# Hybrid layer step: attention, two-direction state-space scan, gated branch merge, output projection

A Trainium2 kernel in Tile, and a series of changes to it. Each change is traced through the code, then its result is given.

The kernel normalises 640 tokens, projects them with weights and activations split into high and low F32R parts, and runs three branches whose gated products are summed into sixteen `merged[d]` tiles. `TE` does the matmuls into PSUM, `V`, `S` and `G` do the elementwise work, and DMAs move intermediate results through DRAM tiles. The pool `h` offers 34 one-slot tags of [128, 640] that successive phases reuse, while smaller rings such as `"gt"`, `"ost"` and `"acc"` turn over inside a phase. Branch jobs queued in `todo` are drained by `fill_br` inside the scan and the attention loop, so that their matmuls fill gaps there. Tile orders engines by the recorded reads and writes, and a tile gets its slot only when the earlier tile's accessors are done.

## The inputs

The reference program's inputs, by name, type and shape:

~~~text
x_prompt: float32 [1, 128, 2048]
x_sample: float32 [1, 512, 2048]
c: float32 [1, 2048]
cache_k: float32 [1, 1, 128, 16, 64]
cache_v: float32 [1, 1, 128, 16, 64]
state_ssm_fwd: float32 [1, 1, 16, 64, 128]
state_ssm_bwd: float32 [1, 1, 16, 64, 128]
c_ctx: float32 [2048]
w_mod: float32 [1, 2048, 6144]
b_mod: float32 [1, 6144]
g_pre: float32 [1, 2048]
g_post: float32 [1, 2048]
w_in: float32 [1, 2048, 16416]
rpb: float32 [1, 16, 15, 31]
conv_w: float32 [1, 2048, 3]
conv_b: float32 [1, 2048]
dt_bias: float32 [1, 2, 16]
a_log: float32 [1, 2, 16]
d_skip: float32 [1, 16]
g_ssm: float32 [1, 1024]
w_s: float32 [1, 8, 128, 128]
b_s: float32 [1, 8, 128]
g_sgu: float32 [1, 1024]
w_br_a: float32 [1, 1024, 2048]
w_br_b: float32 [1, 1024, 2048]
w_br_c: float32 [1, 1024, 2048]
w_out: float32 [1, 2048, 2048]
~~~

## The kernel

This version passes the check below. Parts that the changes do not touch are left out, as marked.

~~~python
from contextlib import ExitStack
import concourse.bass as bass
import concourse.tile as tile
from concourse import mybir
from concourse._compat import with_exitstack
F32 = mybir.dt.float32
F32R = mybir.dt.float32r
AF = mybir.ActivationFunctionType
ALU = mybir.AluOpType
PSUM = bass.MemoryType.PSUM
DRAM = bass.MemoryType.DRAM
P = 128
D = 2048
KD = 16
T = 640
NCH = 5
EPS = 1e-6
NEG = -1.0e30
HALF = 320
NF = 3
MG = (6, 8, 10, 12)
SCRATCH = 1024
PC_BMOD, PC_GPRE, PC_CB, PC_CW, PC_GSSM, PC_GSGU, PC_DSK, PC_DTB, PC_ALOG, PC_GPOST = 0, 48, 64, 80, 128, 136, 144, 152, 184, 216
PC_N = 232
NT_Q, NT_K, NT_V, NT_GA, NT_X, NT_B, NT_C, NT_Z, NT_U, NT_GC, NT_GM = 0, 8, 16, 24, 32, 40, 44, 48, 56, 64, 72
WS = (0, 8, 24, 32)
@with_exitstack
def hybrid_step(ctx: ExitStack, tc: tile.TileContext, a: dict, o: dict):
    nc = tc.nc
    V, S, G, TE = nc.vector, nc.scalar, nc.gpsimd, nc.tensor
    const = ctx.enter_context(tc.tile_pool(name="const", bufs=1))
    hp = ctx.enter_context(tc.tile_pool(name="h", bufs=1))
    wring = ctx.enter_context(tc.tile_pool(name="wring", bufs=3))
    dram = ctx.enter_context(tc.tile_pool(name="dram", bufs=1, space=DRAM))
    psum = {}
    r_dram = dram.tile([P, 8, T], F32, name="r_c")
    o_dram = {b: dram.tile([P, 8, T], F32, name=f"o_{b}") for b in "abc"}
    g_dram = dram.tile([3, KD, P, T], F32, name="g_gate")
    h_dram = dram.tile([P, KD, T], F32, name="h_d")
    m_dram = dram.tile([P, KD, T], F32, name="m_d")
    cv_dram = dram.tile([P, 16, T], F32, name="cv_d")
    kqv_dram = dram.tile([P, 24, T], F32, name="kqv_d")
    sl_dram = {b: dram.tile([P, 8, T], F32, name=f"sl_{b}") for b in "ab"}
    acum_d = dram.tile([2, 16, T], F32, name="acum_d")
    rstd_d = dram.tile([NCH, P], F32, name="rstd_d")
    gate_d = dram.tile([2, KD, P], F32, name="gate_d")
    cm = const.tile([P, 2, P], F32, name="cm")
    ident, ones = cm[:, 0, :], cm[:, 1, :]
    pc = const.tile([P, PC_N], F32, name="pc")
    mhalf = const.tile([P, NCH], F32, name="mhalf")
    V.memset(mhalf, -0.5)
    ssq = const.tile([P, T], F32, name="ssq")
    V.memset(ssq, 0.0)
    gp = ctx.enter_context(tc.tile_pool(name="gp", bufs=1))
    keep_s = ExitStack()
    keep = keep_s.enter_context(tc.tile_pool(name="keep", bufs=1))
    masks = keep.tile([P, 4, P], F32, name="masks")
    tri_f, tri_b, str_f, str_b = (masks[:, i, :] for i in range(4))
    sel = keep.tile([P, 2], F32, name="sel")
    dt = keep.tile([P, 2, NCH, 16], F32, name="dt")
    acum = keep.tile([P, 2, NCH, 16], F32, name="acum")
    cdec = keep.tile([P, 2, NCH, 16], F32, name="cdec")
    wst = keep.tile([P, 2, NCH, 16], F32, name="wst")
    cs = const.tile([P, KD, 32], F32, name="cs")
    gcol = const.tile([P, 2, KD], F32, name="gcol")
    cv_s = ExitStack()
    cvp = cv_s.enter_context(tc.tile_pool(name="cvp", bufs=1))
    def slot(i, dtype, nm):
        return hp.tile([P, T], dtype, tag=f"s{i}", name=nm)
    xT_n = [slot(k, F32, f"xn{k}") for k in range(KD)]
    h_hi = [slot(17 + k, F32R, f"hh{k}") for k in range(KD)]
    h_lo = [None] * KD
    MS = list(range(6, 14)) + list(range(25, 33))
    OS = list(range(17, 25)) + [16, 33] + list(range(6))
    def acc_tile():
        return psum["acc"].tile([P, 2, 512], F32, tag="acc", name="acc")
    turn = [0]
    def sm_tile(i=None):
        if i is None:
            i, turn[0] = turn[0], (turn[0] + 1) % 4
        return psum["sm"].tile([P, 512], F32, tag=f"sm{i}", name=f"sm{i}")
    def rsqrt(out, ss, scale):
        n = out.shape[1]
        V.tensor_scalar(out, ss, scale, EPS, op0=ALU.mult, op1=ALU.add)
        G.tensor_tensor(out, out, mhalf[:, :n], op=ALU.pow)
    def raw_tile():
        return wring.tile([P, 1024], F32, tag="wraw", name="wraw", bufs=5)
    def load_w(src, pool=None, tag="w", bufs=4, first=None, eng=V):
        nk, ncol = src.shape[1], src.shape[2]
        per = 512 // ncol
        raw = raw_tile()
        nc.sync.dma_start(out=raw[:, :nk * ncol].rearrange("p (k c) -> p k c", k=nk), in_=src)
        out = []
        for k0 in range(0, nk, per):
# ... lines 95 to 97 left out
            else:
                hi = (pool or wring).tile([P, 512], F32R, tag=tag + "h", name="whi", bufs=bufs)
                lo = (pool or wring).tile([P, 512], F32R, tag=tag + "l", name="wlo", bufs=bufs)
# ... lines 101 to 122 left out
    def parts(src, n):
        out = []
        for i in range(0, n * P, 512):
            hi = wring.tile([P, 512], F32R, tag="wh", name="whi", bufs=4)
            lo = wring.tile([P, 512], F32R, tag="wl", name="wlo", bufs=4)
            S.copy(hi, src[:, i:i + 512])
            V.tensor_sub(lo, src[:, i:i + 512], hi.bitcast(F32))
            out += [(hi[:, c:c + P], lo[:, c:c + P]) for c in range(0, 512, P)]
        return out
    def fetch(upto):
        while len(fetched) < min(upto, len(wseq)):
# ... lines 134 to 147 left out
            s1 = spool["s"].tile([P, n * P], F32, tag="s", name="s1")
            s2 = spool["s"].tile([P, n * P], F32, tag="s", name="s2")
# ... lines 150 to 161 left out
    def take(*job):
        assert wseq[used[0]] == job, (wseq[used[0]], job)
        fetch(used[0] + 2)
        ws = fetched[used[0]]
        fetched[used[0]] = None
        used[0] += 1
        return ws
    def plain(n, banks):
        ws = take("plain", n)
        for k, (wh, wl) in enumerate(ws):
            for w, x, first, last in ((wh, h_hi, k == 0, False), (wh, h_lo, False, False),
                                      (wl, h_hi, False, k == KD - 1)):
                for s in range(2):
                    TE.matmul(banks[s][:, :HALF], w, x[k][:, s * HALF:(s + 1) * HALF], start=first, stop=last)
# ... lines 176 to 204 left out
    def two_banks():
        return [psum["ab"].tile([P, 512], F32, tag=x, name="acc" + x) for x in "ab"]
    def two(t):
        return t.rearrange("p (s n) -> p s n", s=2)
    def wm_block(pool, src, ps, wbufs):
        n = src.shape[2]
        nk = 1024 // n
        for k0 in range(0, KD, nk):
            wm = pool.tile([P, nk, n], F32, tag="wm", name="wm", bufs=wbufs)
# ... lines 214 to 218 left out
        mrow = pool.tile([P, n], F32, tag="mrow", name="mrow")
        V.tensor_copy(mrow, ps[:, :n])
        return mrow
    dt_raw = cvp.tile([P, NCH, 32], F32, name="dt_raw")
    bt0 = cvp.tile([P, T], F32, tag="bt0", name="bt0")
    psx = ExitStack()
    ps0 = psx.enter_context(tc.tile_pool(name="ps0", bufs=1, space=PSUM))
    def ps_tile(tag, n=512):
        return ps0.tile([P, n], F32, tag=tag, name=tag)
    st = ExitStack()
    xp = st.enter_context(tc.tile_pool(name="xp", bufs=3))
    wmp = st.enter_context(tc.tile_pool(name="wm", bufs=2))
    nc.sync.dma_start(out=cs, in_=a["cT"])
    cth = wmp.tile([P, KD * 32], F32, tag="cth", name="cth", bufs=1)
# ... lines 233 to 236 left out
    for t in range(NCH):
        if t < 4:
            x = [slot(17 + 4 * t + i, F32, f"x{t}{i}")[:, :512] for i in range(4)]
        else:
            x = [gp.tile([P, T], F32, tag=g, name=f"x{g}")[:, :512] for g in ("raw", "sg", "c2")] + [slot(16, F32, "x3")[:, :512]]
        ss = xp.tile([P, 4], F32, tag="ss", name="ss")
        for i in range(4):
            nc.sync.dma_start(out=x[i], in_=(a["x_prompt"] if t == 0 else a["x_sample"][(t - 1) * P:t * P])[:, i * 512:(i + 1) * 512])
            sq = xp.tile([P, 512], F32, tag="sq", name="sq", bufs=2)
# ... lines 246 to 248 left out
        rs = xp.tile([P, 1], F32, tag="rs", name="rs")
# ... lines 250 to 265 left out
    def v_block(k, ts):
        wh, wl = vw[k]
        for t in ts:
            tk = slice(t * P, (t + 1) * P)
            TE.matmul(v_ps[t], h_hi[k][:, tk], wh, start=(k == 0), stop=False)
            TE.matmul(v_ps[t], h_hi[k][:, tk], wl, start=False, stop=False)
            TE.matmul(v_ps[t], h_lo[k][:, tk], wh, start=False, stop=(k == KD - 1))
    mrow = {}
    for k in range(KD + 2):
# ... lines 275 to 281 left out
        if 1 <= k <= KD:
# ... lines 283 to 286 left out
            mc = wmp.tile([P, 2, 2], F32, tag="mc", name="mc")
# ... lines 288 to 306 left out
    with ExitStack() as ph:
        vcp = ph.enter_context(tc.tile_pool(name="vc", bufs=1))
        vc = vcp.tile([P, NCH, 1024], F32, name="vc")
# ... lines 310 to 314 left out
        psum["sm"] = ctx.enter_context(tc.tile_pool(name="sm", bufs=1, space=PSUM))
        psab = ExitStack()
        psum["ab"] = psab.enter_context(tc.tile_pool(name="ab", bufs=2, space=PSUM))
# ... lines 318 to 333 left out
        with ExitStack() as st:
            sg = st.enter_context(tc.tile_pool(name="sgu", bufs=2))
            sg1 = st.enter_context(tc.tile_pool(name="sgu1", bufs=1))
            ws_t = sg1.tile([P, 8, P], F32, name="ws_t")
            nc.sync.dma_start(out=ws_t, in_=a["w_s"])
            bs_h = sg1.tile([P, 8, P], F32, name="bs_h")
            nc.sync.dma_start(out=bs_h, in_=a["b_s"].unsqueeze(0).to_broadcast([P, 8, P]))
            for t in range(NCH):
                st6 = sg.tile([P, 2, 6], F32, tag="st6", name="st6")
                for i in range(2):
                    V.bn_stats(out=st6[:, i, :], in_=vc[:, t, i * 512:(i + 1) * 512])
                mv = sg.tile([P, 2], F32, tag="mv", name="mv")
                V.bn_aggr(out=mv, in_=st6)
                rs = sg.tile([P, 1], F32, tag="rs", name="rs")
                rsqrt(rs, mv[:, 1:2], 1.0)
                V.tensor_scalar(vc[:, t, :], vc[:, t, :], mv[:, 0:1], rs, op0=ALU.subtract, op1=ALU.mult)
            for g in range(8):
# ... lines 351 to 354 left out
                vs = sg.tile([P, T], F32, tag="vs", name="vs")
# ... lines 356 to 363 left out
        with ExitStack() as st:
            sb = st.enter_context(tc.tile_pool(name="dtp", bufs=1))
            NS = 160
            dta = sb.tile([P, 2, NCH, 16], F32, name="dta")
            scr = sb.tile([P, 1824], F32, name="scr")
            def fl(t):
                return t.rearrange("p a c h -> p (a c h)")
# ... lines 371 to 415 left out
    tp = cv_s.enter_context(tc.tile_pool(name="tp", bufs=1))
    spool["s"] = cv_s.enter_context(tc.tile_pool(name="sring", bufs=2))
    def tslot(i, dtype, nm):
        return tp.tile([P, T], dtype, tag=f"t{i}", name=nm)
    H1, H2 = slice(0, HALF), slice(HALF, T)
    cwh = cvp.tile([P, 64], F32, name="cwh")
    V.tensor_scalar_mul(cwh, pc[:, PC_CB:PC_CB + 64], 0.5)
    xpad = cvp.tile([P, 644], F32, tag="xpad", name="xpad")
    V.memset(xpad, 0.0)
    def halves(t):
        return [t[:, H1], t[:, H2]]
    def post_conv(t, x):
# ... lines 428 to 431 left out
        y = cvp.tile([P, 642], F32, tag="cvy", name="cvy")
# ... lines 433 to 436 left out
        r = gp.tile([P, 642], F32, tag="raw", name="cv")
# ... lines 438 to 441 left out
    def load_raw(i):
        t = gp.tile([P, T], F32, tag="raw", name="raw")
        nc.sync.dma_start(out=t, in_=r_dram[:, i, :])
        return t
    def silu_of(x):
        sg = gp.tile([P, T], F32, tag="sg", name="sg")
        for h in range(2):
            hs = (H1, H2)[h]
            S.activation(sg[:, hs], x[h], AF.Sigmoid)
            V.tensor_tensor(sg[:, hs], sg[:, hs], x[h], op=ALU.mult)
        return sg
    def post_c(g, u, gc):
        t = load_raw(g)
        for h in range(2):
            hs = (H1, H2)[h]
            V.tensor_tensor(t[:, hs], t[:, hs], u[h], op=ALU.mult)
        G.tensor_tensor(t, t, silu_of(gc), op=ALU.mult)
        nc.sync.dma_start(out=o_dram["c"][:, g, :], in_=t)
    def post_silu(br, i, x):
        nc.sync.dma_start(out=sl_dram[br][:, i, :], in_=silu_of(x))
    def post_gate(b, d, x):
        sg = gp.tile([P, T], F32, tag="sg", name="sg")
        for h in range(2):
            S.activation(sg[:, (H1, H2)[h]], x[h], AF.Sigmoid)
        nc.sync.dma_start(out=g_dram[b, d], in_=sg)
    def post_kqv(i, x):
        scale = 0.125 if i >= 16 else 1.0
        t = gp.tile([P, T], F32, tag="sg" if i % 2 else "raw", name="kqv")
        lt = t[:, P:].rearrange("p (d r c) -> p r d c", d=8, r=8)
        S.activation(t[:, :P], x[0][:, :P], AF.Copy, scale=scale)
        S.activation(lt[:, 0:3], x[0][:, P:].rearrange("p (r d c) -> p r d c", r=3, d=8), AF.Copy, scale=scale)
        S.activation(lt[:, 3:8], x[1].rearrange("p (r d c) -> p r d c", r=5, d=8), AF.Copy, scale=scale)
        nc.sync.dma_start(out=kqv_dram[:, i, :], in_=t)
    def post(n, x):
        if n < NT_GA:
            i = n - NT_Q
            post_kqv((i + 16) % 24, x)
        elif n < NT_X:
            post_silu("a", n - NT_GA, x)
        elif n < NT_Z:
            post_conv(n - NT_X, x)
        elif n < NT_U:
            post_silu("b", n - NT_Z, x)
        else:
            post_gate((n - NT_GM) // KD, (n - NT_GM) % KD, x)
    t12 = [(tslot(2 * k, F32R, f"t12h{k}"), tslot(2 * k + 1, F32R, f"t12l{k}")) for k in range(8)]
    t4 = [(tslot(16 + 2 * k, F32R, f"t4h{k}"), tslot(17 + 2 * k, F32R, f"t4l{k}")) for k in range(4)]
    def split_to(dst, src, eng=V):
        hi, lo = dst
        S.copy(hi, src)
        eng.tensor_tensor(lo, src, hi.bitcast(F32), op=ALU.subtract)
    def tmp_g(i):
        return gp.tile([P, HALF], F32, tag=f"u{i}", name=f"u{i}")
    def make_t(k):
# ... lines 496 to 500 left out
        else:
            sa = gp.tile([P, T], F32, tag="c2", name="ta")
            nc.sync.dma_start(out=sa, in_=h_dram[:, k, :])
            b21, b22 = [gp.tile([P, HALF], F32, tag=x, name=x) for x in (("u0", "u1"), ("u2", "c1"))[k // 2 % 2]]
# ... lines 505 to 514 left out
    def make_t3(k):
        sa = slot((14, 15)[k // 2 % 2], F32, "tc") if k % 2 else gp.tile([P, T], F32, tag="c2", name="tc")
        b12, b22 = sa[:, H1], sa[:, H2]
        nc.sync.dma_start(out=b12, in_=h_dram[:, k, H2])
        nc.sync.dma_start(out=b22, in_=h_dram[:, k + 8, H2])
        V.tensor_tensor(b22, b22, b12, op=ALU.subtract)
        split_to((h_hi[k][:, H2], h_lo[k][:, H2]), b22)
# ... lines 522 to 527 left out
    for i, (n, g) in enumerate(fill):
        banks = two_banks()
        plain(n, banks)
        hv = [b[:, :HALF] for b in banks]
        if i % 2 == 0:
            u = hv
# ... lines 534 to 540 left out
    HB = {1: [(h_hi[k][:, H1], h_lo[k][:, H1]) for k in ks],
# ... lines 542 to 547 left out
    def out_g():
        c2 = gp.tile([P, T], F32, tag="c2", name="c2")
        return gp.tile([P, HALF], F32, tag="c1", name="c1"), c2[:, H1], c2[:, H2]
# ... lines 551 to 555 left out
    for n, job in enumerate(rest):
        if n == len(rest) - 1:
            for k, tag in enumerate(("cvy", "bt0", "xpad")):
                oc[k] = cvp.tile([P, 644 if tag == "xpad" else T], F32, tag=tag, name="oc")[:, :T]
# ... lines 560 to 563 left out
    branch = {}
    branch["c"] = [(slot(OS[2 * k], F32R, f"oh{k}"), slot(OS[2 * k + 1], F32R, f"ol{k}")) for k in range(8)]
    for k in range(8):
        if k >= 3:
            tag = ("cvy", "bt0", "xpad")[k % 3]
            oc[k] = cvp.tile([P, 644 if tag == "xpad" else T], F32, tag=tag, name="oc")[:, :T]
# ... lines 570 to 573 left out
    psum["acc"] = ctx.enter_context(tc.tile_pool(name="acc", bufs=2, space=PSUM))
    merged = [None] * KD
    p2s = ExitStack()
    p2 = p2s.enter_context(tc.tile_pool(name="p2", bufs=1))
    def operands(br, load):
        out = []
        for k in range(8):
            hl = (slot(OS[2 * k], F32R, f"oh{k}"), slot(OS[2 * k + 1], F32R, f"ol{k}"))
            split_to(hl, load(k))
            out.append(hl)
        branch[br] = out
    def o_tile(br, k):
        t = p2.tile([P, T], F32, tag="ost", name="ost", bufs=3)
        nc.sync.dma_start(out=t, in_=o_dram[br][:, k, :])
        return t
    def gate_ring(name):
        return p2.tile([P, T], F32, tag="gt", name=name, bufs=2)
    def br_tile(b, d):
        gt = gate_ring("gt")
        nc.sync.dma_start(out=gt, in_=g_dram[b, d])
        ws = take("br", b, d)
        ac = acc_tile()
        for k, ((wh, wl), (oh, ol)) in enumerate(zip(ws, branch["abc"[b]])):
            for w, x, first, last in ((wh, oh, k == 0, False), (wh, ol, False, False), (wl, oh, False, k == 7)):
                for s in range(2):
                    TE.matmul(ac[:, s, :HALF], w, x[:, s * HALF:(s + 1) * HALF], start=first, stop=last)
        V.tensor_tensor(two(gt), two(gt), ac[:, :, :HALF], op=ALU.mult)
        if b == 2:
            nc.sync.dma_start(out=m_dram[:, d, :], in_=gt)
            return
        if b == 1:
            merged[d] = slot(MS[d], F32, f"m{d}")
            nc.sync.dma_start(out=merged[d], in_=m_dram[:, d, :])
        G.tensor_tensor(merged[d], merged[d], gt, op=ALU.add)
    todo = []
    def fill_br(n):
        for _ in range(min(n, len(todo))):
            br_tile(*todo.pop(0))
    todo += [(2, d) for d in range(KD)]
    with ExitStack() as ph:
        sb = ph.enter_context(tc.tile_pool(name="ssd", bufs=1))
        s2 = ph.enter_context(tc.tile_pool(name="ssd2", bufs=2))
        def conv_tile(t, r):
            nc.sync.dma_start(out=r, in_=cv_dram[:, t, :])
            return r
        def to_tok(src, r):
            ac = acc_tile()
            for c in range(NCH):
                dst = ac[:, 0, :P] if c == 0 else ac[:, 1, (c - 1) * P:c * P]
                TE.transpose(dst, src[:, c * P:(c + 1) * P], ident)
            V.tensor_copy(r[:, 0, :], ac[:, 0, :P])
            S.copy(r[:, 1:, :], ac[:, 1, :].rearrange("p (c q) -> p c q", c=4))
            return r
        def chunks(t):
            return t.rearrange("p (c q) -> p c q", c=NCH)
        def by_head(t):
            return t.rearrange("p (c e q) -> p c e q", c=NCH, e=2)
        for g in range(4):
            Bt = conv_tile(8 + g, slot(14, F32, "Bt"))
            b_tok = to_tok(Bt, slot(15, F32, "btok").rearrange("p (c q) -> p c q", c=NCH))
            Ct = conv_tile(12 + g, s2.tile([P, T], F32, tag="Ct", name="Ct"))
            cbm = [s2.tile([P, NCH, P], F32, tag=f"cb{d}", name=f"cb{d}") for d in range(2)]
            ac = acc_tile()
            c1, c2 = ac[:, 0, :], ac[:, 1, :]
            for c in range(NCH):
                sl = slice(c * P, (c + 1) * P)
                dst = c1[:, :P] if c == 0 else c2[:, (c - 1) * P:c * P]
                TE.matmul(dst, Bt[:, sl], Ct[:, sl], start=True, stop=True)
            for d, m in enumerate((tri_f, tri_b)):
                V.tensor_tensor(cbm[d][:, 0, :], c1[:, :P], m, op=ALU.mult)
                V.tensor_tensor(cbm[d][:, 1:, :], c2.rearrange("p (c q) -> p c q", c=4),
                                m.unsqueeze(1).to_broadcast([P, 4, P]), op=ALU.mult)
            for hpair in range(2):
                t = 2 * g + hpair
                hs = slice(2 * t, 2 * t + 2)
                xT = conv_tile(t, s2.tile([P, T], F32, tag="xT", name="xT"))
                x_tok = to_tok(xT, s2.tile([P, NCH, P], F32, tag="xtok", name="xtok"))
                xd = [slot(MS[2 * (t % 2) + d], F32, f"xd{d}") for d in range(2)]
                xw = [slot(MS[4 + 2 * (t % 2) + d], F32, f"xw{d}") for d in range(2)]
                for dst, w in ((xw, wst), (xd, dt)):
                    for d in range(2):
                        G.tensor_tensor(by_head(dst[d]), x_tok.rearrange("p c (e q) -> p c e q", e=2),
                                        w[:, d, :, hs].unsqueeze(3).to_broadcast([P, NCH, 2, 64]), op=ALU.mult)
                As, Ms = [], []
                for e in range(2):
                    h = 2 * t + e
                    A = sb.tile([P, 2, T], F32, tag=f"A{h % 4}", name="A")
                    nc.sync.dma_start(out=A, in_=acum_d[:, h, :].unsqueeze(0).to_broadcast([P, 2, T]))
                    E = [slot(MS[8 + 2 * (h % 4) + d], F32, f"E{d}") for d in range(2)]
                    for d in range(2):
                        for c in range(NCH):
                            S.activation(E[d][:, c * P:(c + 1) * P], A[:, d, c * P:(c + 1) * P], AF.Relu,
                                         bias=acum[:, d, c, h:h + 1], scale=-1.0)
                    for d in range(2):
                        S.activation(E[d], E[d], AF.Exp, scale=-1.0)
                        V.tensor_tensor(chunks(E[d]), chunks(E[d]), cbm[d], op=ALU.mult)
                    S.activation(A[:, :, P:], A[:, :, P:], AF.Exp)
# ... lines 671 to 674 left out
                for d in range(2):
                    hd = sb.tile([P, 4, P], F32, tag=f"hst{d}", name=f"hst{d}")
                    order = (1, 2, 3, 4) if d == 0 else (4, 3, 2, 1)
                    nc.sync.dma_start(out=hd[:, order[0] - 1, :], in_=a["state_f" if d == 0 else "state_b"][:, t * P:(t + 1) * P])
                    sp = sm_tile(d)
                    xc = chunks(xw[d])
                    for i, c in enumerate(order[:3]):
                        TE.matmul(sp[:, i * P:(i + 1) * P], b_tok[:, c, :], xc[:, c, :], start=True, stop=True)
                    TE.matmul(sp[:, 384:512], xc[:, 0, :], b_tok[:, 0, :], start=True, stop=True)
                    for i in range(3):
                        c, cn = order[i], order[i + 1]
                        for e in range(2):
                            es = slice(64 * e, 64 * e + 64)
                            V.scalar_tensor_tensor(out=hd[:, cn - 1, es], in0=hd[:, c - 1, es],
                                                   scalar=cdec[:, d, c, 2 * t + e:2 * t + e + 1],
                                                   in1=sp[:, i * P + 64 * e:i * P + 64 * e + 64],
                                                   op0=ALU.mult, op1=ALU.add)
                    so = s2.tile([P, P], F32, tag="so", name="so")
                    S.copy(so, sp[:, 384:512])
                    nc.scalar.dma_start(out=o["new_state_fwd" if d == 0 else "new_state_bwd"][t * P:(t + 1) * P, :], in_=so)
                    hst.append(hd)
                yp, ys = sm_tile(2), sm_tile(3)
                for c in range(NCH):
                    for d in range(2):
                        for e in range(2):
                            es = slice(64 * e, 64 * e + 64)
                            dst = yp[es, :P] if c == 0 else ys[es, (c - 1) * P:c * P]
                            TE.matmul(dst, chunks(xd[d])[:, c, es], Ms[e][d][:, c * P:(c + 1) * P], start=(d == 0),
                                      stop=(c == 0 and d == 1), tile_position=(0, 64 * e))
                    if c:
# ... lines 705 to 707 left out
                                TE.matmul(ys[es, (c - 1) * P:c * P], hst[d][:, c - 1, es],
                                          As[e][:, d, c * P:(c + 1) * P], start=False, stop=(d == 1),
                                          tile_position=(0, 64 * e))
                fill_br(2 if t < 7 else 0)
                dsk = pc[:, PC_DSK + t:PC_DSK + t + 1]
                y2 = gp.tile([P, T], F32, tag=("raw", "sg")[t % 2], name="y2")
                V.scalar_tensor_tensor(out=y2[:, :P], in0=xT[:, :P], scalar=dsk, in1=yp[:, :P],
                                       op0=ALU.mult, op1=ALU.add)
                V.scalar_tensor_tensor(out=y2[:, P:], in0=xT[:, P:], scalar=dsk, in1=ys,
                                       op0=ALU.mult, op1=ALU.add)
                zs = gate_ring("zs")
                nc.sync.dma_start(out=zs, in_=sl_dram["b"][:, t, :])
                G.tensor_tensor(y2, y2, zs, op=ALU.mult)
                nc.sync.dma_start(out=o_dram["b"][:, t, :], in_=y2)
                S.activation(zs, y2, AF.Square)
                G.tensor_tensor(ssq, ssq, zs, op=ALU.add)
        ps = sm_tile()
        for c in range(NCH):
            TE.matmul(ps[:, 2 * c:2 * c + 2], ssq[:, c * P:(c + 1) * P], ones[:, :2], start=True, stop=True)
        rcol = const.tile([P, NCH], F32, name="rcol")
        rsqrt(rcol, ps[:, 0:2 * NCH].rearrange("p (c two) -> p c two", two=2)[:, :, 0], 1.0 / 1024)
        ps = sm_tile()
        TE.transpose(ps[:NCH, :P], rcol, ident)
        rrow = gp.tile([NCH, P], F32, tag="c1", name="rrow")
        V.tensor_copy(rrow, ps[:NCH, :P])
        nc.sync.dma_start(out=rstd_d, in_=rrow)
        nc.sync.dma_start(out=ssq, in_=rstd_d.rearrange("c p -> (c p)").unsqueeze(0).to_broadcast([P, T]))
        fill_br(KD)
    def o_norm(k):
        t = o_tile("b", k)
        V.scalar_tensor_tensor(out=t, in0=t, scalar=pc[:, PC_GSSM + k:PC_GSSM + k + 1], in1=ssq,
                               op0=ALU.mult, op1=ALU.mult)
        return t
    operands("b", o_norm)
    todo += [(1, d) for d in range(KD)]
    with ExitStack() as ph:
        at = ph.enter_context(tc.tile_pool(name="att", bufs=2))
        a1 = ph.enter_context(tc.tile_pool(name="att1", bufs=1))
        cv = a1.tile([P, 1024], F32, name="cv")
        nc.sync.dma_start(out=cv, in_=a["cache_v"])
        kc = a1.tile([P, 8, P], F32, name="kc")
        nc.sync.dma_start(out=kc, in_=a["cache_k"])
        def softmax(s, n, mx):
            nm = at.tile([P, 1], F32, tag="nm", name="nm", bufs=4)
            V.tensor_scalar_mul(nm, mx, -1.0)
            sm = at.tile([P, 1], F32, tag="sum", name="sum", bufs=4)
            S.activation(s, s, AF.Exp, bias=nm, accum_out=sm)
            rc = at.tile([P, 1], F32, tag="rc", name="rc", bufs=4)
            V.reciprocal(rc, sm)
            S.activation(s, s, AF.Copy, scale=rc)
        def kqv(i, tag):
            t = at.tile([P, T], F32, tag=tag, name=tag)
            nc.sync.dma_start(out=t, in_=kqv_dram[:, i, :])
            return t
        def loc(t, col, n):
            return t[:, P + 8 * col:P + 8 * (col + n)]
        for j in range(8):
            bj = at.tile([P, 2, 3, 384], F32, tag="bias", name="bias")
# ... lines 766 to 770 left out
            ko = at.tile([P, P], F32, tag="ko", name="ko")
# ... lines 772 to 774 left out
            vk = at.tile([P, 8, P], F32, tag="vk", name="vk")
            for half in range(2):
                ps = sm_tile(3)
                for i in range(4):
                    n = 4 * half + i
                    src = vT[:, :P] if n == 0 else loc(vT, 8 * (n - 1), 16)
                    TE.transpose(ps[:, i * P:(i + 1) * P], src, ident)
                (S.copy if half else V.tensor_copy)(vk[:, 4 * half:4 * half + 4, :], ps.rearrange("p (k c) -> p k c", k=4))
            nc.sync.dma_start(out=o["new_cache_v"][:, cs_], in_=vk[:, 0, :])
            qT = kqv(16 + j, "qT")
            fill_br(2)
            oT = slot(15, F32, "oT") if j % 2 else gp.tile([P, T], F32, tag="raw", name="oT")
            pts = at.tile([P, 2, 384], F32, tag="pt", name="pt")
            qk = [sm_tile(0), sm_tile(3)]
            for e in range(2):
                es = slice(64 * e, 64 * e + 64)
                TE.matmul(qk[e][:, :P], qT[es, :P], kT[es, :P], start=True, stop=True)
            for e in range(2):
                mx = at.tile([P, 1], F32, tag="mx", name="mx", bufs=4)
                V.reduce_max(mx, qk[e][:, :P], axis=mybir.AxisListType.X)
                s = at.tile([P, 384], F32, tag="s", name="s", bufs=4)
# ... lines 796 to 801 left out
            for e in range(2):
                es = slice(64 * e, 64 * e + 64)
                TE.matmul(op[es, :P], vk[:, 0, es], pts[:, e, :P], start=True, stop=True, tile_position=(0, 64 * e))
            V.tensor_copy(oT[:, :P], op[:, :P])
            op = sm_tile(2)
            for b in range(4):
                ws = WS[b]
                pts = at.tile([P, 2, 384], F32, tag="pt", name="pt")
                qk = [sm_tile(0), sm_tile(3)]
                for i in range(2):
                    for e in range(2):
                        es = slice(64 * e, 64 * e + 64)
                        qb = loc(qT, 16 * b, 16)[es]
                        if i == 0:
                            TE.matmul(qk[e][:, :256], qb, loc(kT, ws, 32)[es], start=True, stop=True)
                        else:
                            TE.matmul(qk[e][:, 256:384], qb, kc[es, j, :], start=True, stop=True)
                for e in range(2):
                    s = at.tile([P, 384], F32, tag="s", name="s", bufs=4)
                    mx = at.tile([P, 1], F32, tag="mx", name="mx", bufs=4)
                    V.tensor_tensor_reduce(out=s, in0=qk[e][:, :384], in1=bj[:, e, (0, 1, 1, 2)[b], :], scale=1.0,
                                           scalar=-3.0e38, op0=ALU.add, op1=ALU.max, accum_out=mx)
                    softmax(s, 384, mx)
                    ps = sm_tile(1)
# ... lines 826 to 834 left out
            V.tensor_copy(oT[:, P:].rearrange("p (r d c) -> p d r c", r=8, d=8),
                          op.rearrange("p (d r c) -> p d r c", d=8, r=8))
            ga = gate_ring("gas")
            nc.sync.dma_start(out=ga, in_=sl_dram["a"][:, j, :])
            G.tensor_tensor(oT, oT, ga, op=ALU.mult)
            nc.sync.dma_start(out=o_dram["a"][:, j, :], in_=oT)
    pas = ExitStack()
    pa = pas.enter_context(tc.tile_pool(name="pa", bufs=1))
    branch["a"] = []
    for k in range(8):
        t = pa.tile([P, T], F32, name=f"oa{k}")
        nc.sync.dma_start(out=t, in_=o_dram["a"][:, k, :])
        branch["a"].append((pa.tile([P, T], F32R, name=f"oah{k}"), pa.tile([P, T], F32R, name=f"oal{k}")))
        split_to(branch["a"][k], t)
    fill_br(KD)
    m_hi, m_lo = [None] * KD, [None] * KD
    for d in range(KD):
        br_tile(0, d)
        if d < 8:
            m_hi[d], m_lo[d] = slot(OS[2 * d], F32R, f"mh{d}"), slot(OS[2 * d + 1], F32R, f"ml{d}")
            split_to((m_hi[d], m_lo[d]), merged[d], G if d in MG else V)
    pas.close()
    p2s.close()
    keep_s.close()
    tp = ctx.enter_context(tc.tile_pool(name="tp2", bufs=1))
    for d in range(8, KD):
        m_hi[d], m_lo[d] = tslot(24 + 2 * (d - 8), F32R, f"mh{d}"), tslot(25 + 2 * (d - 8), F32R, f"ml{d}")
        split_to((m_hi[d], m_lo[d]), merged[d], G if d in MG else V)
    yp = ctx.enter_context(tc.tile_pool(name="y", bufs=1))
    ya = {}
    ssy = [yp.tile([P, 4], F32, name=f"ssy{t}") for t in range(NCH)]
    def x_rows(t):
        return a["x_prompt"] if t == 0 else a["x_sample"][(t - 1) * P:t * P]
    xr = []
    for t in range(3):
        if t < 2:
            pieces = [tslot(16 + 4 * t + m, F32, f"xr{t}{m}") for m in range(4)]
        else:
            pieces = [gp.tile([P, T], F32, tag=g, name=f"xr{g}") for g in ("raw", "sg", "c2")]
            pieces.append(slot(14, F32, "xr3"))
        xr.append([p_[:, :512] for p_ in pieces])
        for m in range(4):
            nc.sync.dma_start(out=xr[t][m], in_=x_rows(t)[:, m * 512:(m + 1) * 512])
    gps = {}
    def mod_gate():
        done = None
        for j in range(9):
            if j < 8:
                ga = yp.tile([P, 2, 256], F32, tag="ga", name="ga", bufs=2)
            for k in range(KD if j < 8 else 0):
                if k % 4 == 0:
                    wm = yp.tile([P, 4, 256], F32, tag="gx", name="wm", bufs=2)
                    nc.sync.dma_start(out=wm, in_=a["w_mg"][j, :, k:k + 4, :])
                for g in range(2):
                    if k == 0:
                        V.tensor_scalar_mul(ga[:, g, :], wm[:, 0, :], cs[:, 0, g:g + 1])
                    else:
                        V.scalar_tensor_tensor(out=ga[:, g, :], in0=wm[:, k % 4, :], scalar=cs[:, k, g:g + 1], in1=ga[:, g, :],
                                               op0=ALU.mult, op1=ALU.add)
                yield
            if done is not None:
                ps = gps["bank"][:, 8 * j:8 * j + 8]
                for g in range(2):
                    for m in range(2):
                        TE.matmul(ps[:, 4 * g + 2 * m:4 * g + 2 * m + 2], done[:, g, m * P:(m + 1) * P], ones[:, :2], start=True, stop=True)
                V.tensor_copy(gcol[:, :, 2 * j - 2:2 * j], ps.rearrange("p (g m two) -> p g m two", g=2, m=2)[:, :, :, 0])
            done = ga
    def gate_rows():
        V.tensor_tensor(gcol, gcol, pc[:, PC_BMOD + 32:PC_BMOD + 48].unsqueeze(1).to_broadcast([P, 2, KD]), op=ALU.add)
        V.tensor_tensor(gcol, gcol, pc[:, PC_GPOST:PC_GPOST + 16].unsqueeze(1).to_broadcast([P, 2, KD]), op=ALU.mult)
        ps = gps["bank"][:, P:2 * P]
        TE.transpose(ps[:32, :], gcol.rearrange("p g n -> p (g n)"), ident)
        grow = gp.tile([P, HALF], F32, tag="c1", name="grow")[:32, :P]
        V.tensor_copy(grow, ps[:32, :])
        nc.sync.dma_start(out=gate_d.rearrange("g n p -> (g n) p"), in_=grow)
        for n in range(4):
            gb = yp.tile([P, 2, 512], F32, tag="gx", name="gb", bufs=2)
            nc.sync.dma_start(out=gb, in_=gate_d.rearrange("g n p -> g (n p)")[:, n * 512:(n + 1) * 512].unsqueeze(0).to_broadcast([P, 2, 512]))
            for t in range(NCH if n < 3 else 0):
                V.tensor_tensor(ya[t, n], ya[t, n], gb[:, min(t, 1), :], op=ALU.mult)
        return gb
    mg = mod_gate()
    fin = []
    for n in range(4):
        ac = acc_tile()
        v_ps = [sm_tile(i) for i in range(4)] + [ac[:, 0, :]]
        gps["bank"] = ac[:, 1, :]
        if n == 3:
            for _ in mg:
                pass
            gb = gate_rows()
        def mm(k, t, wh, wl):
            tk = slice(t * P, (t + 1) * P)
            TE.matmul(v_ps[t], m_hi[k][:, tk], wh, start=(k == 0), stop=False)
            TE.matmul(v_ps[t], m_hi[k][:, tk], wl, start=False, stop=False)
            TE.matmul(v_ps[t], m_lo[k][:, tk], wh, start=False, stop=(k == KD - 1))
        last = []
        for k0, nk in ([(0, 1)] + [(k, 2) for k in range(1, KD - 1, 2)] + [(KD - 1, 1)] if n == 3 else [(k, 2) for k in range(0, KD, 2)]):
            first = None
            if n == 3 and k0 == KD - 5:
                first = [[yp.tile([P, 512], F32R, name=f"{x}{i}_last", tag=f"{x}{i}_last") for x in "hl"] for i in range(2)]
# ... lines 936 to 941 left out
            for _ in range(6):
                next(mg, None)
        if n == 3:
            for t in (3, 4):
# ... lines 946 to 949 left out
        for t in range(NCH):
            for k, wh, wl in last:
                mm(k, t, wh, wl)
            i = n * NCH + t
            ya[t, n] = slot(MS[i], F32, f"y{i}")[:, :512] if n < 3 else v_ps[t]
            S.activation(ssq[:, :512], v_ps[t], AF.Square, accum_out=ssy[t][:, n:n + 1])
            if n < 3:
                V.tensor_copy(ya[t, n], v_ps[t])
                continue
            V.tensor_tensor(ya[t, n], v_ps[t], gb[:, min(t, 1), :], op=ALU.mult)
            rs = yp.tile([P, 1], F32, name=f"rs{t}")
            V.reduce_sum(rs, ssy[t], axis=mybir.AxisListType.X)
            rsqrt(rs, rs, 1.0 / D)
            fin.append(rs)
            for f in {0: (), NCH - 1: (t - 1, t)}.get(t, (t - 1,)):
                dst = o["y_prompt"] if f == 0 else o["y_sample"][(f - 1) * P:f * P]
                for m in range(4):
                    if m == 1 or f < 3 and m == 2:
                        S.activation(ya[f, m], ya[f, m], AF.Copy, scale=fin[f])
                        G.tensor_tensor(xr[f][m], ya[f, m], xr[f][m], op=ALU.add)
                    else:
                        V.scalar_tensor_tensor(out=xr[f][m], in0=ya[f, m], scalar=fin[f], in1=xr[f][m],
# ... lines 972 to 1033 left out
_OUTS = [("y_prompt", (128, 2048), (1, 128, 2048)), ("y_sample", (512, 2048), (1, 512, 2048)),
         ("new_cache_k", (128, 1024), (1, 1, 128, 16, 64)), ("new_cache_v", (128, 1024), (1, 1, 128, 16, 64)),
         ("new_state_fwd", (1024, 128), (1, 1, 16, 64, 128)), ("new_state_bwd", (1024, 128), (1, 1, 16, 64, 128))]
def kernel(**inputs):
# ... lines 1038 to 1041 left out
    for name, v in _layout(inputs).items():
        arrays[f"in_{name}"] = v
        a[name] = nc.dram_tensor(f"in_{name}", v.shape, F32, kind="ExternalInput").ap()
    for name, shape, _ in _OUTS:
        o[name] = nc.dram_tensor(f"out_{name}", shape, F32, kind="ExternalOutput").ap()
# ... lines 1047 to 1051 left out
~~~

## The check

Each version is built for the chip and then run in the instruction-level simulator with its race detector on. The run must end, and the outputs must be finite and agree with the reference within bounds. A version can fail by a data race (a PSUM bank conflict among them), a semaphore race, a deadlock, NaN or inf, wrong values, a read of memory that it has not written, or a refusal by the build. The simulator fills memory that was never written with NaN and refuses most reads of bytes that still belong to an earlier tile. Tile gives a tile its slot at its first write; tiles of one tag take their slots in the order in which the code first writes them, while other ready work may be reordered; a deadlock over slots is found when the kernel is built.

## Change 1, to the kernel above

~~~diff
--- before.py
+++ after.py
@@ -877,28 +877,27 @@
             nc.sync.dma_start(out=xr[t][m], in_=x_rows(t)[:, m * 512:(m + 1) * 512])
     gps = {}
     def mod_gate():
-        done = None
-        for j in range(9):
-            if j < 8:
-                ga = yp.tile([P, 2, 256], F32, tag="ga", name="ga", bufs=2)
-            for k in range(KD if j < 8 else 0):
-                if k % 4 == 0:
-                    wm = yp.tile([P, 4, 256], F32, tag="gx", name="wm", bufs=2)
-                    nc.sync.dma_start(out=wm, in_=a["w_mg"][j, :, k:k + 4, :])
-                for g in range(2):
-                    if k == 0:
-                        V.tensor_scalar_mul(ga[:, g, :], wm[:, 0, :], cs[:, 0, g:g + 1])
-                    else:
-                        V.scalar_tensor_tensor(out=ga[:, g, :], in0=wm[:, k % 4, :], scalar=cs[:, k, g:g + 1], in1=ga[:, g, :],
-                                               op0=ALU.mult, op1=ALU.add)
+        for j in range(8):
+            ga = yp.tile([P, 2, 256], F32, tag="ga", name="ga")
+            for k in range(KD):
+                if k % 2 == 0:
+                    wm = yp.tile([P, 2, 256], F32, tag="wm", name="wm", bufs=2)
+                    nc.sync.dma_start(out=wm, in_=a["w_mg"][j, :, k:k + 2, :])
+                w0 = wm[:, k % 2, :]
+                if k == 0:
+                    V.tensor_scalar_mul(ga[:, 0, :], w0, cs[:, 0, 0:1])
+                    S.activation(ga[:, 1, :], w0, AF.Copy, scale=cs[:, 0, 1:2])
+                else:
+                    V.scalar_tensor_tensor(out=ga[:, 0, :], in0=w0, scalar=cs[:, k, 0:1], in1=ga[:, 0, :],
+                                           op0=ALU.mult, op1=ALU.add)
+                    S.activation(w0, w0, AF.Copy, scale=cs[:, k, 1:2])
+                    G.tensor_tensor(ga[:, 1, :], ga[:, 1, :], w0, op=ALU.add)
                 yield
-            if done is not None:
-                ps = gps["bank"][:, 8 * j:8 * j + 8]
-                for g in range(2):
-                    for m in range(2):
-                        TE.matmul(ps[:, 4 * g + 2 * m:4 * g + 2 * m + 2], done[:, g, m * P:(m + 1) * P], ones[:, :2], start=True, stop=True)
-                V.tensor_copy(gcol[:, :, 2 * j - 2:2 * j], ps.rearrange("p (g m two) -> p g m two", g=2, m=2)[:, :, :, 0])
-            done = ga
+            ps = gps["bank"][:, 8 * j:8 * j + 8]
+            for g in range(2):
+                for m in range(2):
+                    TE.matmul(ps[:, 4 * g + 2 * m:4 * g + 2 * m + 2], ga[:, g, m * P:(m + 1) * P], ones[:, :2], start=True, stop=True)
+            V.tensor_copy(gcol[:, :, 2 * j:2 * j + 2], ps.rearrange("p (g m two) -> p g m two", g=2, m=2)[:, :, :, 0])
     def gate_rows():
         V.tensor_tensor(gcol, gcol, pc[:, PC_BMOD + 32:PC_BMOD + 48].unsqueeze(1).to_broadcast([P, 2, KD]), op=ALU.add)
         V.tensor_tensor(gcol, gcol, pc[:, PC_GPOST:PC_GPOST + 16].unsqueeze(1).to_broadcast([P, 2, KD]), op=ALU.mult)
@@ -908,7 +907,7 @@
         V.tensor_copy(grow, ps[:32, :])
         nc.sync.dma_start(out=gate_d.rearrange("g n p -> (g n) p"), in_=grow)
         for n in range(4):
-            gb = yp.tile([P, 2, 512], F32, tag="gx", name="gb", bufs=2)
+            gb = yp.tile([P, 2, 512], F32, tag="gb", name="gb", bufs=2)
             nc.sync.dma_start(out=gb, in_=gate_d.rearrange("g n p -> g (n p)")[:, n * 512:(n + 1) * 512].unsqueeze(0).to_broadcast([P, 2, 512]))
             for t in range(NCH if n < 3 else 0):
                 V.tensor_tensor(ya[t, n], ya[t, n], gb[:, min(t, 1), :], op=ALU.mult)
~~~

`mod_gate` splits each step between `V` and an `S`/`G` pair that scales `w0` in place, keeps `ga` in one slot, projects it at the end of the same `j`, and gives `wm` and `gb` separate tags. Two things are to be checked: whether `V` reads `w0` before `S.activation` overwrites it, and whether `ga` is rewritten only after the matmuls into `gps["bank"]` have read it.

For k of 1 or more the printed order is `V.scalar_tensor_tensor` reading `w0`, then `S.activation(w0, w0, AF.Copy, scale=cs[:, k, 1:2])`, then the `G.tensor_tensor` that adds `w0` into `ga[:, 1, :]`. Tile records V's read, holds S's write behind it, and holds G's read behind S. At k = 0 both engines only read `w0`, and even and odd k use separate halves of `wm`. V therefore always reads unscaled weights.

`ga` has one slot in `yp`. Each j yields 16 times, and its four matmuls and the copy into `gcol` stand before the next `ga` tile. That tile's first write waits for all accessors of the old one, the matmuls included, and those need nothing from j + 1.

The projections use columns 0 to 63 of `gps["bank"]`; `gate_rows` uses 128 to 255. Each matmul is a complete group in bank 1 of `ac`. The Trainium skill's page "PSUM — Partial Sum Buffer" says a starting matmul clears flags only in its own bank, so `v_ps[4]` in bank 0 keeps its sum.

Verdict: it passes the check.

Result: the version passed the check.

## Change 2, on top of change 1

~~~diff
--- before.py
+++ after.py
@@ -37,7 +37,6 @@
     o_dram = {b: dram.tile([P, 8, T], F32, name=f"o_{b}") for b in "abc"}
     g_dram = dram.tile([3, KD, P, T], F32, name="g_gate")
     h_dram = dram.tile([P, KD, T], F32, name="h_d")
-    m_dram = dram.tile([P, KD, T], F32, name="m_d")
     cv_dram = dram.tile([P, 16, T], F32, name="cv_d")
     kqv_dram = dram.tile([P, 24, T], F32, name="kqv_d")
     sl_dram = {b: dram.tile([P, 8, T], F32, name=f"sl_{b}") for b in "ab"}
@@ -583,11 +582,11 @@
             out.append(hl)
         branch[br] = out
     def o_tile(br, k):
-        t = p2.tile([P, T], F32, tag="ost", name="ost", bufs=3)
+        t = (gp if k % 2 else p2).tile([P, T], F32, tag="c2" if k % 2 else "ost", name="ost")
         nc.sync.dma_start(out=t, in_=o_dram[br][:, k, :])
         return t
     def gate_ring(name):
-        return p2.tile([P, T], F32, tag="gt", name=name, bufs=2)
+        return p2.tile([P, T], F32, tag="gt", name=name, bufs=3)
     def br_tile(b, d):
         gt = gate_ring("gt")
         nc.sync.dma_start(out=gt, in_=g_dram[b, d])
@@ -597,26 +596,26 @@
             for w, x, first, last in ((wh, oh, k == 0, False), (wh, ol, False, False), (wl, oh, False, k == 7)):
                 for s in range(2):
                     TE.matmul(ac[:, s, :HALF], w, x[:, s * HALF:(s + 1) * HALF], start=first, stop=last)
-        V.tensor_tensor(two(gt), two(gt), ac[:, :, :HALF], op=ALU.mult)
         if b == 2:
-            nc.sync.dma_start(out=m_dram[:, d, :], in_=gt)
-            return
-        if b == 1:
             merged[d] = slot(MS[d], F32, f"m{d}")
-            nc.sync.dma_start(out=merged[d], in_=m_dram[:, d, :])
-        G.tensor_tensor(merged[d], merged[d], gt, op=ALU.add)
+        dst = merged[d] if b == 2 else gt
+        V.tensor_tensor(two(dst), two(gt), ac[:, :, :HALF], op=ALU.mult)
+        if b < 2:
+            G.tensor_tensor(merged[d], merged[d], gt, op=ALU.add)
     todo = []
     def fill_br(n):
         for _ in range(min(n, len(todo))):
             br_tile(*todo.pop(0))
     todo += [(2, d) for d in range(KD)]
+    fill_br(2)
     with ExitStack() as ph:
         sb = ph.enter_context(tc.tile_pool(name="ssd", bufs=1))
         s2 = ph.enter_context(tc.tile_pool(name="ssd2", bufs=2))
         def conv_tile(t, r):
             nc.sync.dma_start(out=r, in_=cv_dram[:, t, :])
             return r
-        def to_tok(src, r):
+        def to_tok(src, pool, tag):
+            r = pool.tile([P, NCH, P], F32, tag=tag, name="tok_" + tag)
             ac = acc_tile()
             for c in range(NCH):
                 dst = ac[:, 0, :P] if c == 0 else ac[:, 1, (c - 1) * P:c * P]
@@ -630,7 +629,7 @@
             return t.rearrange("p (c e q) -> p c e q", c=NCH, e=2)
         for g in range(4):
             Bt = conv_tile(8 + g, slot(14, F32, "Bt"))
-            b_tok = to_tok(Bt, slot(15, F32, "btok").rearrange("p (c q) -> p c q", c=NCH))
+            b_tok = to_tok(Bt, sb, "btok")
             Ct = conv_tile(12 + g, s2.tile([P, T], F32, tag="Ct", name="Ct"))
             cbm = [s2.tile([P, NCH, P], F32, tag=f"cb{d}", name=f"cb{d}") for d in range(2)]
             ac = acc_tile()
@@ -647,9 +646,10 @@
                 t = 2 * g + hpair
                 hs = slice(2 * t, 2 * t + 2)
                 xT = conv_tile(t, s2.tile([P, T], F32, tag="xT", name="xT"))
-                x_tok = to_tok(xT, s2.tile([P, NCH, P], F32, tag="xtok", name="xtok"))
-                xd = [slot(MS[2 * (t % 2) + d], F32, f"xd{d}") for d in range(2)]
-                xw = [slot(MS[4 + 2 * (t % 2) + d], F32, f"xw{d}") for d in range(2)]
+                x_tok = to_tok(xT, s2, "xtok")
+                xd = [slot(MS[14 + d], F32, f"xd{d}") if t % 2 else sb.tile([P, T], F32, tag=f"xd{d}", name=f"xd{d}")
+                      for d in range(2)]
+                xw = [slot((15, MS[13])[d], F32, f"xw{d}") for d in range(2)]
                 for dst, w in ((xw, wst), (xd, dt)):
                     for d in range(2):
                         G.tensor_tensor(by_head(dst[d]), x_tok.rearrange("p c (e q) -> p c e q", e=2),
@@ -659,7 +659,8 @@
                     h = 2 * t + e
                     A = sb.tile([P, 2, T], F32, tag=f"A{h % 4}", name="A")
                     nc.sync.dma_start(out=A, in_=acum_d[:, h, :].unsqueeze(0).to_broadcast([P, 2, T]))
-                    E = [slot(MS[8 + 2 * (h % 4) + d], F32, f"E{d}") for d in range(2)]
+                    E = [sb.tile([P, T], F32, tag=f"E{h % 4}{d}", name=f"E{d}") if h % 4 < 2 else
+                         slot(MS[9 + 2 * (h % 4 - 2) + d], F32, f"E{d}") for d in range(2)]
                     for d in range(2):
                         for c in range(NCH):
                             S.activation(E[d][:, c * P:(c + 1) * P], A[:, d, c * P:(c + 1) * P], AF.Relu,
@@ -708,7 +709,7 @@
                                 TE.matmul(ys[es, (c - 1) * P:c * P], hst[d][:, c - 1, es],
                                           As[e][:, d, c * P:(c + 1) * P], start=False, stop=(d == 1),
                                           tile_position=(0, 64 * e))
-                fill_br(2 if t < 7 else 0)
+                fill_br(1 if t < 7 else 0)
                 dsk = pc[:, PC_DSK + t:PC_DSK + t + 1]
                 y2 = gp.tile([P, T], F32, tag=("raw", "sg")[t % 2], name="y2")
                 V.scalar_tensor_tensor(out=y2[:, :P], in0=xT[:, :P], scalar=dsk, in1=yp[:, :P],
@@ -782,7 +783,7 @@
                 (S.copy if half else V.tensor_copy)(vk[:, 4 * half:4 * half + 4, :], ps.rearrange("p (k c) -> p k c", k=4))
             nc.sync.dma_start(out=o["new_cache_v"][:, cs_], in_=vk[:, 0, :])
             qT = kqv(16 + j, "qT")
-            fill_br(2)
+            fill_br(3)
             oT = slot(15, F32, "oT") if j % 2 else gp.tile([P, T], F32, tag="raw", name="oT")
             pts = at.tile([P, 2, 384], F32, tag="pt", name="pt")
             qk = [sm_tile(0), sm_tile(3)]
~~~

The `b == 2` products stay in `merged[d]` in SBUF instead of passing through `m_dram`, with `E`, `xd`, `xw`, `btok`, the rings and the `fill_br` counts rearranged. Two things are to be checked: whether `o_tile` reuses `"c2"` and `"ost"` only after their earlier readers finish, and whether every `merged[d]` written during the scan avoids slots that `E`, `xd` or `xw` still need.

`o_norm` calls `o_tile` for k = 0 to 7: even k take `"ost"` in `p2`, odd k take `"c2"` in `gp`, one slot each. A tile is loaded by DMA, scaled in place by `V.scalar_tensor_tensor`, and read by the copy and the subtraction in `split_to`. The DMA for k + 2 is the next first write of that tag, so it waits for those accessors of k, and none of them needs tile k + 2. Their outputs go to `OS` slots, whose `branch["c"]` readers end with the `fill_br(KD)` written before. Both tags turn over safely.

The call before the scan takes d = 0 and 1, and t = 0 to 6 take d = 2 to 8, one each. These sit in `MS[0]` to `MS[8]`, slots 6 to 13 and 25. At odd t `E` uses `MS[9]` to `MS[12]` and `xd` uses `MS[14]` and `MS[15]`; `xw` uses slot 15 and `MS[13]`. That is 15 and 26 to 32, so the sets are disjoint. Jobs 9 to 15 come after t = 7, and their `MS` slots wait for scan tiles whose readers all stand earlier in the code.

Verdict: it passes the check.

Result: the version passed the check.

## Change 3, on top of change 2

~~~diff
--- before.py
+++ after.py
@@ -709,7 +709,7 @@
                                 TE.matmul(ys[es, (c - 1) * P:c * P], hst[d][:, c - 1, es],
                                           As[e][:, d, c * P:(c + 1) * P], start=False, stop=(d == 1),
                                           tile_position=(0, 64 * e))
-                fill_br(1 if t < 7 else 0)
+                fill_br(2 if 0 < t < 6 else 0)
                 dsk = pc[:, PC_DSK + t:PC_DSK + t + 1]
                 y2 = gp.tile([P, T], F32, tag=("raw", "sg")[t % 2], name="y2")
                 V.scalar_tensor_tensor(out=y2[:, :P], in0=xT[:, :P], scalar=dsk, in1=yp[:, :P],
@@ -783,7 +783,7 @@
                 (S.copy if half else V.tensor_copy)(vk[:, 4 * half:4 * half + 4, :], ps.rearrange("p (k c) -> p k c", k=4))
             nc.sync.dma_start(out=o["new_cache_v"][:, cs_], in_=vk[:, 0, :])
             qT = kqv(16 + j, "qT")
-            fill_br(3)
+            fill_br(2)
             oT = slot(15, F32, "oT") if j % 2 else gp.tile([P, T], F32, tag="raw", name="oT")
             pts = at.tile([P, 2, 384], F32, tag="pt", name="pt")
             qk = [sm_tile(0), sm_tile(3)]
~~~

`fill_br` now runs two jobs at each `t` from 1 to 5 of the scan and none at other `t`, and two per `j` in attention. Two things are to be checked: whether the slots `MS[9]` to `MS[12]` are free of `merged[d]` whenever `E` takes them, and whether all `(1, d)` jobs are taken before `br_tile(0, d)` starts.

`MS[9]` to `MS[12]` are slots 26 to 29, each a tag with one slot. The call before the scan takes d = 0 and 1; t = 1 takes 2 and 3, and so on to 8 and 9 at t = 4. So `merged[9]` takes slot 26 at t = 4. At t = 5, h = 10 gives h % 4 = 2, and `E[0]` asks for `MS[9]`, slot 26 again. Its first Relu waits until `merged[9]` is released.

That release needs the add of job (1, 9), whose matmuls read `branch["b"]`. `o_norm` builds that branch with `ssq`, which sums `zs` over all eight t. At t = 5 `zs` is the square of `y2`, made from `yp` and `ys`, whose matmuls consume the decay factors in `E` through `Ms[e][d]`. The Relu waits for `merged[9]`, and `merged[9]` waits for the Relu. At t = 7, h = 14 and 15 would collide with `merged[9]` to `merged[11]` too, but t = 5 comes first.

Eight passes of `fill_br(2)` take all 16 (1, d) jobs before `br_tile(0, d)`. That order holds, yet slot 26 deadlocks the build.

Verdict: it deadlocks.

Result: the version deadlocked.

~~~text
DeadlockException: Deadlock detected!
Tile ost_20643 (needed by I-20644, InstDMACopy from kernel.py::586) is waiting for a slot of tag 'ost' (without tag= or offset=, a tile's tag is its name) of pool 'p2' (bufs=1); all of that tag's slots are held by ost_20629.
Tile A_20239 (needed by I-20240, InstDMACopy from kernel.py::661) is waiting for a slot of tag 'A2' of pool 'ssd' (bufs=1); all of that tag's slots are held by A_19812.
Tile A_20259 (needed by I-20260, InstDMACopy from kernel.py::661) is waiting for a slot of tag 'A3' of pool 'ssd' (bufs=1); all of that tag's slots are held by A_19832.
Tile ost_20650 (needed by I-20651, InstDMACopy from kernel.py::586) is waiting for a slot of tag 'c2' of pool 'gp' (bufs=1); all of that tag's slots are held by ost_20636.
[cut]
~~~

## Change 4, on top of change 2

~~~diff
--- before.py
+++ after.py
@@ -582,11 +582,11 @@
             out.append(hl)
         branch[br] = out
     def o_tile(br, k):
-        t = (gp if k % 2 else p2).tile([P, T], F32, tag="c2" if k % 2 else "ost", name="ost")
+        t = p2.tile([P, T], F32, tag="ost", name="ost", bufs=2)
         nc.sync.dma_start(out=t, in_=o_dram[br][:, k, :])
         return t
     def gate_ring(name):
-        return p2.tile([P, T], F32, tag="gt", name=name, bufs=3)
+        return p2.tile([P, T], F32, tag="gt", name=name, bufs=2)
     def br_tile(b, d):
         gt = gate_ring("gt")
         nc.sync.dma_start(out=gt, in_=g_dram[b, d])
@@ -709,7 +709,7 @@
                                 TE.matmul(ys[es, (c - 1) * P:c * P], hst[d][:, c - 1, es],
                                           As[e][:, d, c * P:(c + 1) * P], start=False, stop=(d == 1),
                                           tile_position=(0, 64 * e))
-                fill_br(1 if t < 7 else 0)
+                fill_br(2 if 0 < t < 6 else 0)
                 dsk = pc[:, PC_DSK + t:PC_DSK + t + 1]
                 y2 = gp.tile([P, T], F32, tag=("raw", "sg")[t % 2], name="y2")
                 V.scalar_tensor_tensor(out=y2[:, :P], in0=xT[:, :P], scalar=dsk, in1=yp[:, :P],
~~~

`o_tile` uses a two-slot `"ost"` ring in `p2`, `gate_ring` drops to two slots, and the scan calls `fill_br(2)` for `t` from 1 to 5 only. Two things are to be checked: whether two `"gt"` slots serve `gt`, `zs` and `gas` without a circular wait, and whether each `E` tile's slot is free of a live `merged[d]` when `E` is first written.

At t = 5 `fill_br(2)` takes both `"gt"` slots for d = 10 and 11, and `zs` of t = 5 follows on the same ring. Each `gt` is released by the `V.tensor_tensor` into `merged[10]` or `merged[11]`, in `MS[10]` and `MS[11]`, slots 27 and 28. In code order `E` of h = 10 and h = 11 has those slots first. So `zs` moves only once one of those `E` tiles of t = 5 has been read; the ring hangs on the second place.

The call before the scan took d = 0 and 1, and t = 1 to 4 took 2 to 9, so `merged[9]` holds `MS[9]`, slot 26, from t = 4. At t = 5, h = 10 gives `E[0]` the same one-slot tag, and its first Relu waits for `merged[9]`.

`merged[9]` is released only after the add of job (1, 9), which needs `branch["b"]`. `o_norm` makes that from `ssq`, the sum over all eight t. At t = 5 it needs `y2`, from `yp` and `ys`, whose matmuls consume `E` through `Ms[e][d]`. The Relu and `merged[9]` wait for each other, and the build deadlocks.

Verdict: it deadlocks.

Result: the version deadlocked.

~~~text
DeadlockException: Deadlock detected!
Tile ost_20643 (needed by I-20644, InstDMACopy from kernel.py::586) is waiting for a slot of tag 'ost' (without tag= or offset=, a tile's tag is its name) of pool 'p2' (bufs=2); all of that tag's slots are held by ost_20629, ost_20636.
Tile A_20239 (needed by I-20240, InstDMACopy from kernel.py::661) is waiting for a slot of tag 'A2' of pool 'ssd' (bufs=1); all of that tag's slots are held by A_19812.
Tile A_20259 (needed by I-20260, InstDMACopy from kernel.py::661) is waiting for a slot of tag 'A3' of pool 'ssd' (bufs=1); all of that tag's slots are held by A_19832.
Tile xr3_24793 (needed by I-24797, InstDMACopy from kernel.py::878) is waiting for a slot of tag 's14' of pool 'h' (bufs=1); all of that tag's slots are held by Bt_20057.
[cut]
~~~

## Change 5, on top of change 2

~~~diff
--- before.py
+++ after.py
@@ -607,7 +607,6 @@
         for _ in range(min(n, len(todo))):
             br_tile(*todo.pop(0))
     todo += [(2, d) for d in range(KD)]
-    fill_br(2)
     with ExitStack() as ph:
         sb = ph.enter_context(tc.tile_pool(name="ssd", bufs=1))
         s2 = ph.enter_context(tc.tile_pool(name="ssd2", bufs=2))
~~~

The `fill_br(2)` call before the scan is removed, so the `(2, d)` jobs begin inside the scan and more remain for its closing `fill_br(KD)`. Two things are to be checked: whether all `(2, d)` jobs read `branch["c"]` before `operands("b", o_norm)` refills the `OS` slots, and whether each `merged[d]` takes its `MS` slot only after the last scan tile there.

`fill_br(1 if t < 7 else 0)` now takes d = 0 to 6 at t = 0 to 6, and the closing `fill_br(KD)` takes min(16, 9) = 9 jobs, d = 7 to 15. That call stands in front of `operands("b", o_norm)`, and each `br_tile(2, d)` binds `branch["c"]` when it is called. The new `hi` and `lo` tiles of `operands` use the same one-slot `OS` tags, so their first writes wait until the matmuls of all 16 jobs have read the old ones. The jobs still come in the order (2, 0) to (2, 15), as `take` asserts. Every job reads the right operands.

During the scan `merged[0]` to `merged[6]` take `MS[0]` to `MS[6]`, slots 6 to 12. The scan itself uses slots 14 and 15 and `MS[9]` to `MS[15]`, slots 26 to 32, so no slot is shared. `merged[7]` and `merged[8]` go to slots 13 and 25, also outside that set. `merged[9]` to `merged[15]` are first written after t = 7 in code order; each waits for the last `E`, `xw` or `xd` tile in its slot, and no reader of those tiles needs a `merged[d]`.

Verdict: it passes the check.

Result: the version passed the check.
